# A change to a kernel

A Trainium2 kernel in raw Bass. Each change is traced through the code before it is run; then its result is given, and at the end why.

## The inputs

From the reference program:

~~~python
D_MODEL = 1024
BATCH = 1
SEQ = 256
DEPTH = 2
DEC_BATCH = 8
DEC_SEQ = 1
PAST_LEN = 2048
PAGE_SIZE = 128
SSM_HEAD_DIM = 64
SSM_INNER = D_MODEL
SSM_HEADS = SSM_INNER // SSM_HEAD_DIM
SSM_GROUPS = 2
SSM_STATE = 128
CONV_WIDTH = 4
CONV_DIM = SSM_INNER + 2 * SSM_GROUPS * SSM_STATE
SSD_CHUNK = 128
CMLP_WIDTH = D_MODEL
CMLP_GROUPS = 8
CMLP_GROUP_DIM = CMLP_WIDTH // CMLP_GROUPS
CMLP_CHUNK = 128
FFN_DIM = 2816
N_EXPERTS = 8
TOP_K = 2
EPS = 1e-6
IN_SIZES = (SSM_INNER, CONV_DIM, SSM_HEADS, CMLP_WIDTH, CMLP_WIDTH, D_MODEL, D_MODEL)
IN_DIM = SSM_INNER + CONV_DIM + SSM_HEADS + 2 * CMLP_WIDTH + 2 * D_MODEL
kernel_name = 'hybrid_ssd_chunkmlp_moe_step'
~~~

The reference program's inputs, by name, type and shape:

~~~text
x_prompt: float32 [1, 256, 1024]
x_sample: float32 [8, 1, 1024]
state_ssm: float32 [2, 8, 16, 64, 128]
state_conv: float32 [2, 8, 3, 1536]
c_prompt: float32 [1, 1024]
c_sample: float32 [8, 1024]
w_mod: float32 [2, 1024, 6144]
b_mod: float32 [2, 6144]
mix_pre_g: float32 [2, 1024]
mix_post_g: float32 [2, 1024]
ffn_pre_g: float32 [2, 1024]
ffn_post_g: float32 [2, 1024]
w_in: float32 [2, 1024, 6672]
conv_w: float32 [2, 4, 1536]
conv_b: float32 [2, 1536]
dt_bias: float32 [2, 16]
a_log: float32 [2, 16]
d_skip: float32 [2, 16]
ssm_norm_g: float32 [2, 1024]
w_ssd_out: float32 [2, 1024, 1024]
cmlp_ln_g: float32 [2, 1024]
cmlp_ln_b: float32 [2, 1024]
w_spatial: float32 [2, 8, 128, 128]
b_spatial: float32 [2, 8, 128]
w_cmlp_out: float32 [2, 1024, 1024]
w_o: float32 [2, 1024, 1024]
ffn_wg: float32 [1, 1024, 2816]
ffn_wu: float32 [1, 1024, 2816]
ffn_wd: float32 [1, 2816, 1024]
router_w: float32 [1, 1024, 8]
router_b: float32 [1, 8]
exp_wg: float32 [1, 8, 1024, 2816]
exp_wu: float32 [1, 8, 1024, 2816]
exp_wd: float32 [1, 8, 2816, 1024]
~~~

## The kernel

This version passes the check below. Parts that the changes do not touch are left out, as marked.

~~~python
from contextlib import ExitStack
import concourse.bass as bass
from concourse import mybir
F32 = mybir.dt.float32
F32R = mybir.dt.float32r
ALU = mybir.AluOpType
ACT = mybir.ActivationFunctionType
AX = mybir.AxisListType
P = 128
# ... lines 10 to 17 stand in the diff
tok_turned tok_ready x_tok b_tok xdt_ready bt_ready cb_ready cbm_ready cumb_ready seg_ready ce_exp
last_ready wend_arg wend_ready mix_exp mix_ready ce_ready xw_ready y_part y_taken st_part st_ready
st_turned st_copied st_out
bc_turned bc_ready bc_spread s_in0 s_in1 s_new s_out0 s_out1 samp_used samp_done
# ... lines 22 to 27 left out
def hybrid_ssd_chunkmlp_moe_step(nc, A, O):
    D = A["x_prompt"].shape[2]
    S = A["x_prompt"].shape[1]
    B = A["x_sample"].shape[0]
    L = A["w_in"].shape[0]
    T = S + B
    KT = D // P
# ... lines 35 to 37 left out
    CD = A["conv_w"].shape[2]
    CT = CD // P
    CK = A["conv_w"].shape[1]
    G = (CD - D) // (2 * NS)
    R = H // G
    F = A["ffn_wg"].shape[2]
    FT = F // P
    E = A["exp_wg"].shape[1]
    Q = 128
# ... lines 47 to 52 stand in the diff
    for name in ("u", "v", "ga", "gb"):
        IN_COL[name] = at
        at += D
    IN_CHUNKS = {"xbc": CD // CW, "z": D // CW, "u": D // CW, "v": D // CW, "ga": D // CW, "gb": D // CW}
    KG = [(k, min(KT, FT - k)) for k in range(0, FT, KT)]
    N0, Q0 = {}, {}
    n = q = 0
    def phase(key, chunks, groups):
        nonlocal n, q
# ... lines 62 to 69 stand in the diff
            phase((name, l), k, k)
        for name in ("ssd_out", "cmlp_out", "w_o"):
            phase((name, l), KT // MT, KT // MT)
        for e in range(1 if l % 2 == 0 else E):
            phase(("gu", l, e), 2 * FT // MT, 2 * FT // MT)
            phase(("wd", l, e), len(KG) * KT // MT, KT // MT)
    EN = 2 * FT // MT + len(KG) * KT // MT
    EQ = 2 * FT // MT + KT // MT
    ROWS = {}
    at = 0
    for name, rows in (("b_mod", 6 * KT), ("mix_pre_g", KT), ("mix_post_g", KT), ("ffn_pre_g", KT),
                       ("ffn_post_g", KT), ("conv_w", CK * CT), ("conv_b", CT), ("ssm_norm_g", KT),
                       ("cmlp_ln_g", KT), ("cmlp_ln_b", KT)):
        ROWS[name] = (at, rows)
        at += rows
    NROW = at
    RT = -(-NROW // P)
    assert ROWS["conv_b"][0] == P
    ctx = ExitStack()
# ... lines 89 to 97 stand in the diff
        xlo = sb("xlo", [P, KT, T], F32R)
        rs = sb("rs", [P, 2, T])
        ident = sb("ident", [P, P])
        ones = sb("ones", [P, P])
        tri = sb("tri", [P, P])
        earlier = sb("earlier", [P, E, E])
# ... lines 104 to 111 stand in the diff
        rw = sb("rw", [P, KT, E])
        rb = sb("rb", [1, E])
        spb = sb("spb", [KT, L, Q])
        w00 = sb("w00", [KT, L])
# ... lines 116 to 120 left out
        sgb = sb("sgb", [P, KT, T], F32, mixer)
# ... lines 122 to 141 left out
        ysm = sb("ysm", [P, KT, B], F32, mixer)
        tmp = sb("tmp", [P, CT, B], F32, mixer)
        diag = sb("diag", [KT, 2, KT], F32, mixer)
# ... lines 145 to 150 stand in the diff
        sg = sb("sg", [P, MT, T], F32, ffn)
        gu = sb("gu", [P, MT, T], F32, ffn)
        cbc = sb("cbc", [P, E, T], F32, ffn)
        lg = sb("lg", [P, 3, E], F32, ffn)
        cmp_ = sb("cmp_", [P, E, E], F32, ffn)
        eqm = sb("eqm", [P, E, E], F32, ffn)
        rank = sb("rank", [P, 3, E], F32, ffn)
        top = sb("top", [P, 3, 8], F32, ffn)
# ... lines 159 to 165 stand in the diff
        tail = ce[:, :, :].rearrange("p h q -> p (h q)")
        sring = ce[:, :, :].rearrange("p (s k) n -> p s k n", s=2)
        sprod = xw[:, :].rearrange("p (k n) -> p k n", k=KT)
        hst = mix[:, 0:KT, :]
        vtok = mix[:, :, :].rearrange("p (c g) q -> p c (g q)", c=NQ)
        wsp = ce[:, 0:KT, :]
        wT = xdt[:, :].rearrange("p (g q) -> p g q", g=KT)
        acc = ctx.enter_context(nc.psum_tensor("acc", [P, 4, 512], F32))
# ... lines 174 to 180 stand in the diff
        block = ctx.enter_context(nc.Block())
        def row(name, l, k=None):
            r0, rows = ROWS[name]
            return PT[:, l, r0:r0 + rows] if k is None else PT[:, l, r0 + k:r0 + k + 1]
        def bc(ap, axis, shape):
            return ap.unsqueeze(axis).to_broadcast(shape)
        def loop(eng, count, body, peel=0):
# ... lines 188 to 228 stand in the diff
            ins.then_inc(sem["w_used"], 1)
        def pe_phase(pe, key, count, hi, lo, cols, peel=0):
            n0, q0 = N0[key], Q0[key]
            def body(i):
                for c in range(2):
                    if not (isinstance(i, int) and q0 + c + 2 * i < 2):
                        pe.wait_ge(acc_free[(q0 + c) % 2], (q0 + c) // 2 + i)
                    products(pe, n0 + c + 2 * i, (n0 + c) % 2, (q0 + c) % 2, True, True, hi, lo, cols)
            loop(pe, count // 2, body, peel)
        def act_phase(act, key, count, epilogue=None, peel=0):
            n0, q0 = N0[key], Q0[key]
            def body(i):
                for c in range(2):
                    split_hi(act, n0 + c + 1, i)
                    if epilogue:
                        act.wait_ge(sem["w_used"], n0 + c + 1 + 2 * i)
                        pair = (q0 + c) % 2
                        epilogue(i, c, acc[:, 2 * pair:2 * pair + 2, 0:T]).then_inc(acc_free[pair], 1)
            loop(act, count // 2, body, peel)
        def dve_phase(dve, key, count, epilogue=None, peel=0, cols=T):
            n0, q0 = N0[key], Q0[key]
            def body(i):
                for c in range(2):
                    split_lo(dve, n0 + c + 1, i)
                    if epilogue:
                        dve.wait_ge(sem["w_used"], n0 + c + 1 + 2 * i)
                        pair = (q0 + c) % 2
                        epilogue(i, c, acc[:, 2 * pair:2 * pair + 2, 0:cols]).then_inc(acc_free[pair], 1)
            loop(dve, count // 2, body, peel)
        def xs(part):
            return lambda k: part[:, k, :]
# ... lines 260 to 266 stand in the diff
                load(sp, n, n % 2, H, A["w_in"][l].rearrange("(k p) m -> p k m", p=P)[:, :, D + CD:D + CD + H])
                for name in ("z", "u", "v", "ga", "gb"):
                    load_phase(sp, (name, l), A["w_in"][l], IN_COL[name], IN_CHUNKS[name])
                for name, w in (("ssd_out", A["w_ssd_out"]), ("cmlp_out", A["w_cmlp_out"]), ("w_o", A["w_o"])):
                    load_phase(sp, (name, l), w[l], 0, KT // MT)
                def expert(e, wg, wu, wd):
                    n0 = N0["gu", l, 0]
# ... lines 274 to 281 left out
                    n1 = N0["wd", l, 0]
# ... lines 283 to 293 left out
                else:
                    with sp.Fori(0, E) as e:
                        expert(e, A["exp_wg"][l // 2, e], A["exp_wu"][l // 2, e], A["exp_wd"][l // 2, e])
        @block.gpsimd
        def _(pool):
            pool.wait_ge(sem["ctok_zero"], 1)
            pool.dma_start(ctok[0:1, :], A["c_prompt"]).then_inc(sem["c_in"], 16)
            pool.dma_start(ctok[1:1 + B, :], A["c_sample"]).then_inc(sem["c_in"], 16)
            pool.memset(ident[:, :], 0.0).then_inc(sem["ident_zero"], 1)
            pool.memset(tri[:, :], 1.0).then_inc(sem["ident_zero"], 1)
            pool.memset(spread[:, :], 1.0).then_inc(sem["ident_zero"], 1)
            pool.memset(earlier[:, :, :], 1.0).then_inc(sem["ident_zero"], 1)
            pool.wait_ge(sem["ident_zero"], 4)
            pool.affine_select(out=ident[:, :], in_=ident[:, :], compare_op=ALU.not_equal, fill=1.0, base=0,
                               pattern=[[-1, P]], channel_multiplier=1).then_inc(sem["consts"], 1)
            pool.affine_select(out=tri[:, :], in_=tri[:, :], compare_op=ALU.is_ge, fill=0.0, base=0,
                               pattern=[[1, P]], channel_multiplier=-1).then_inc(sem["consts"], 1)
            pool.affine_select(out=spread[:, :], in_=spread[:, :], compare_op=ALU.is_ge, fill=0.0, base=0,
                               pattern=[[1, D]], channel_multiplier=-HD).then_inc(sem["consts"], 1)
            pool.wait_ge(sem["consts"], 3)
            pool.affine_select(out=spread[:, :], in_=spread[:, :], compare_op=ALU.is_ge, fill=0.0, base=HD - 1,
# ... lines 315 to 320 stand in the diff
                           else A["vectors"][name][l].rearrange("(c p) -> c p", p=P))
                    c0 = (l * RT + r0 // P) * P
                    pool.dma_start(ptok[r0 % P:r0 % P + rows, c0:c0 + P], src).then_inc(sem["params_in"], 16)
            for l in range(L):
                pool.dma_start(stok[0:B * (CK - 1), l * CD:(l + 1) * CD],
                               A["state_conv"][l].rearrange("b k c -> (b k) c")).then_inc(sem["states_in"], 16)
            for c in range(NQ):
                pool.dma_start(xtok[:, c * D:(c + 1) * D], A["x_prompt"][0, c * Q:(c + 1) * Q, :]).then_inc(sem["x_in"], 16)
            pool.dma_start(xtok[0:B, NQ * D:(NQ + 1) * D], A["x_sample"][:, 0, :]).then_inc(sem["x_in"], 16)
            for k, v in enumerate((A["dt_bias"], A["a_log"], A["d_skip"])):
                pool.dma_start(headp[:, k, :], v.rearrange("l h -> h l"), allow_slow_non_contiguous=True).then_inc(sem["sp_in"], 16)
            pool.dma_start(spb[:, :, :], A["b_spatial"].rearrange("l g q -> g l q")).then_inc(sem["sp_in"], 16)
            for l in range(L):
                pool.dma_start(w00[:, l:l + 1], A["w_spatial"][l, :, 0, 0:1], allow_slow_non_contiguous=True).then_inc(sem["sp_in"], 16)
            pool.dma_start(rw[:, :, :], A["router_w"][0].rearrange("(k p) e -> p k e", p=P)).then_inc(sem["route_in"], 16)
            pool.dma_start(rb[:, :], A["router_b"]).then_inc(sem["route_in"], 16)
            pool.dma_start(O["conv_s"][:, :, 0:CK - 2, :], A["state_conv"][:, :, 1:CK - 1, :]).then_inc(sem["conv_keep"], 16)
            for l in range(L):
# ... lines 339 to 345 left out
                pool.wait_ge(sem["y_part"], (l + 1) * NQ)
# ... lines 347 to 360 left out
                pool.dma_start(wsp, A["w_spatial"][l].rearrange("g t s -> t g s")).then_inc(sem["w_sp_in"], 16)
# ... lines 362 to 366 left out
            pool.dma_start(O["y_s"][:, 0, :], xtok[0:B, NQ * D:(NQ + 1) * D]).then_inc(sem["y_out"], 16)
            pool.wait_ge(sem["y_out"], 16 * (NQ + 1))
            pool.wait_ge(sem["conv_keep"], 16)
            pool.wait_ge(sem["tail_out"], 32 * L)
            pool.wait_ge(sem["st_out"], 16 * L)
            for s in range(2):
                pool.wait_ge(s_out[s], 8 * L * B)
            pool.wait_ge(sem["vs_out"], 16 * L)
        @block.tensor
        def _(pe):
            def sum_tiles(v, src, out, k0=0, k1=KT):
                for k in range(k0, k1):
                    ins = pe.matmul(out, ones[:, :], src[:, k, :], start=k == k0, stop=k == k1 - 1)
                return ins
# ... lines 381 to 387 stand in the diff
            ins.then_inc(sem["c_turned"], 1)
            pe.wait_ge(sem["params_in"], 16 * L * len(ROWS))
            for l in range(L):
                for r in range(RT):
                    rows = min(P, NROW - r * P)
                    c0 = (l * RT + r) * P
                    ins = pe.transpose(ms[:, 1, l * NROW + r * P:l * NROW + r * P + rows], ptok[0:rows, c0:c0 + P],
                                       ident[0:rows, 0:rows])
            ins.then_inc(sem["params_turned"], 1)
            SR = B * (CK - 1)
            pe.wait_ge(sem["states_in"], 16 * L)
# ... lines 399 to 402 left out
            ins.then_inc(sem["state_turned"], 1)
            pe.wait_ge(sem["x_in"], 16 * (NQ + 1))
            pe.wait_ge(sem["state_ready"], 1)
            pe.wait_ge(sem["params_ready"], 1)
            pe.wait_ge(sem["c_lo"], 1)
            for c in range(NQ + 1):
                rows = Q if c < NQ else B
                if c >= 2:
                    pe.wait_ge(sem["x_ready"], c - 1)
                for k in range(KT):
                    bank = 2 * (c % 2) + k // 4
# ... lines 414 to 426 stand in the diff
                for name in ("z", "u", "v", "ga", "gb"):
                    pe_phase(pe, (name, l), IN_CHUNKS[name], xs(xhi), xs(xlo), T)
                for k in range(CT):
                    ins = pe.transpose(ms[0:CK - 1 + B, k // 4, (k % 4) * P:(k % 4 + 1) * P],
                                       xrawv[:, k, S:S + CK - 1 + B], ident[:, :])
# ... lines 432 to 480 left out
                pe.wait_ge(sem["st_ready"], (l + 1) * NQ)
                pe.wait_ge(sem["y_taken"], (l + 1) * NQ)
# ... lines 483 to 514 left out
                for c in range(NQ):
                    if c:
                        pe.wait_ge(sem["v_tok_ready"], l * NQ + c)
# ... lines 518 to 522 left out
                pe.wait_ge(sem["v_tok_ready"], (l + 1) * NQ)
# ... lines 524 to 562 left out
                def expert(e):
                    n0, q0 = N0["gu", l, 0], Q0["gu", l, 0]
                    def gates(i):
                        for c in range(2):
                            pe.wait_ge(acc_free[(q0 + c) % 2], (q0 + c) // 2 + i + EQ // 2 * e)
# ... lines 568 to 571 left out
                    n1, q1 = N0["wd", l, 0], Q0["wd", l, 0]
                    def downs(i):
                        for g in range(2):
                            pair = (q1 + g) % 2
                            pe.wait_ge(acc_free[pair], (q1 + g) // 2 + i + EQ // 2 * e)
                            for s, (k0, nk) in enumerate(KG):
                                pe.wait_ge(acc_free[(q0 + 1) % 2], (q0 + 1) // 2 + (k0 + nk) // MT + EQ // 2 * e)
# ... lines 579 to 590 left out
            pe.wait_ge(sem["x_ready"], 3 + 2 * L)
# ... lines 592 to 600 left out
        def _(act):
            def norm_sq(v, src):
                act.activation(hf[:, :, :], src[:, :, :], ACT.Square).then_inc(sem["sq_ready"], 1)
            def norm_rs(v):
                act.wait_ge(sem["inv_ready"], v)
                act.activation(rs[:, 0, :], rs[:, 0, :], ACT.Sqrt).then_inc(sem["rs_ready"], 1)
            def hi_of_x(v, src):
                act.activation(xhi[:, :, :], src[:, :, :], ACT.Copy).then_inc(sem["xs_hi"], 1)
# ... lines 609 to 624 stand in the diff
                hi_of_x(5 * l + 1, hf)
                S3 = CK - 1
                act_phase(act, ("xbc", l), IN_CHUNKS["xbc"], lambda i, c, banks: act.activation(
                    xrawv[:, bass.ds(4 * i + 2 * c, 2), S3:S3 + T], banks, ACT.Copy))
                split_hi(act, N0["dt", l] + 1, 0)
# ... lines 630 to 635 stand in the diff
                act.activation(tail[0:CK - 1 + B, 0:CD], msf[0:CK - 1 + B, 0:CD], ACT.Copy).then_inc(sem["tail_ready"], 1)
                act.wait_ge(sem["conv_done"], l + 1)
                act.activation(xc[:, :], xc[:, :], ACT.Silu).then_inc(sem["xc_ready"], 1)
# ... lines 639 to 643 left out
                act.activation(spx[:, :, :], ms[:, 3, 0:KT * (2 * B + 1)].rearrange("p (k c) -> p k c", k=KT),
                               ACT.Copy).then_inc(sem["spread_copied"], 1)
                for c in range(NQ):
# ... lines 647 to 660 left out
                    if c == 0:
                        act.wait_ge(sem["st_part"], v + 1)
                        act.activation(hT[:, :], msf[:, 1024:2048], ACT.Copy).then_inc(sem["st_ready"], 1)
                act.wait_ge(sem["st_turned"], l + 1)
                act.activation(hst.rearrange("p k n -> p (k n)"), msf[:, 0:1024], ACT.Copy).then_inc(sem["st_copied"], 1)
                act.wait_ge(sem["bc_turned"], l + 1)
                act.activation(bct[:, :], ms[0:B, 2, :], ACT.Copy).then_inc(sem["bc_ready"], 1)
# ... lines 668 to 679 left out
                act.activation(xw[0:B, :], msf[0:B, 0:D], ACT.Copy).then_inc(sem["vs_copied"], 1)
                act.wait_ge(sem["st_out"], 16 * (l + 1))
                for c in range(NQ):
                    act.wait_ge(sem["v_tok"], l * NQ + c + 1)
                    act.activation(vtok[:, c, :], msf[:, 0:D], ACT.Copy).then_inc(sem["v_tok_ready"], 1)
# ... lines 685 to 688 left out
                act.wait_ge(sem["w_used"], N0["cmlp_out", l])
# ... lines 690 to 695 left out
                act.wait_ge(acc_free[0], Q0["gu", l, 0] // 2 + Q0["gu", l, 0] % 2)
                act.wait_ge(acc_free[1], Q0["gu", l, 0] // 2)
                norm_sq(4 * l + 2, zs)
                norm_rs(4 * l + 2)
                act.wait_ge(sem["x_ready"], 4 + 2 * l)
# ... lines 701 to 705 left out
                if l % 2:
# ... lines 707 to 710 left out
                    act.activation(comb[:, :], ms[0:E, 2, 0:T], ACT.Copy).then_inc(sem["combine_ready"], 1)
                    for e in range(E):
                        act.wait_ge(sem["combine_spread"], e + 1)
                        act.activation(cbc[:, e, :], ms[:, e % 4, 0:T], ACT.Copy).then_inc(sem["combine_spread_ready"], 1)
# ... lines 715 to 746 stand in the diff
                    with act.Fori(0, E - 1) as e:
                        expert(e, 1 + FT // MT, False)
                    expert(E - 1, 1 + FT // MT, True)
                act.wait_ge(acc_free[0], Q0["wd", l, 0] // 2 + (KT // MT // 2) + (EQ // 2 * (E - 1) if l % 2 else 0)
                            + (Q0["wd", l, 0] % 2))
                act.wait_ge(acc_free[1], Q0["wd", l, 0] // 2 + (KT // MT // 2) + (EQ // 2 * (E - 1) if l % 2 else 0))
                norm_sq(4 * l + 4, facc)
                norm_rs(4 * l + 4)
                if l < L - 1:
                    act.wait_ge(sem["x_ready"], 5 + 2 * l)
        @block.vector
        def _(dve):
# ... lines 759 to 774 left out
            def modulated(l, k, v, hv):
# ... lines 776 to 782 left out
                dve.tensor_tensor(hf[:, :, S:T], hf[:, :, S:T], sh[:, :, 1:1 + B], ALU.add).then_inc(sem["h_ready"], 1)
            def add_normed(l, k, v, src):
                norm_inv(v)
                dve.wait_ge(sem["rs_ready"], v)
                then(dve.tensor_tensor(src[:, :, :], src[:, :, :], bc(rs[:, 0, :], 1, [P, KT, T]), ALU.mult))
                g = mod[:, l, (3 * k + 2) * KT:(3 * k + 3) * KT, :]
                for t in range(KT):
                    dve.scalar_tensor_tensor(out=x[:, t, 0:S], in0=src[:, t, 0:S], scalar=g[:, t, 0:1],
                                             in1=x[:, t, 0:S], op0=ALU.mult, op1=ALU.add)
# ... lines 792 to 806 stand in the diff
            for c in range(NQ + 1):
                rows = Q if c < NQ else B
                dve.wait_ge(sem["x_turned"], c + 1)
                b0 = 2 * (c % 2)
# ... lines 811 to 824 stand in the diff
                    g = mod[:, l, (3 * k + 2) * KT:(3 * k + 3) * KT, :]
                    dve.scalar_tensor_tensor(out=sc, in0=sc, scalar=1.0, in1=bc(row(pre, l), 2, [P, KT, NC]),
                                             op0=ALU.add, op1=ALU.mult)
# ... lines 828 to 833 stand in the diff
                ins = dve.memset(xrawv[:, :, 0:CK - 1], 0.0)
                then(ins)
                dve_phase(dve, ("xbc", l), IN_CHUNKS["xbc"])
                n, q = N0["dt", l], Q0["dt", l]
                split_lo(dve, n + 1, 0)
                dve.wait_ge(sem["w_used"], n + 1)
                dve.tensor_scalar(dth[:, 1, :], acc[0:H, 2 * (q % 2), 0:T], headp[:, 0, l:l + 1], None, ALU.add) \
                    .then_inc(acc_free[q % 2], 1)
                for name in ("z", "u", "v", "ga", "gb"):
                    dve_phase(dve, (name, l), IN_CHUNKS[name])
                for k in range(CK):
                    for t in range(CT):
                        src = xrawv[:, t, k:k + S]
# ... lines 847 to 861 left out
                dve.tensor_tensor(xs_, xs_, bc(row("conv_b", l), 2, [P, CT, B]), ALU.add).then_inc(sem["conv_done"], 1)
# ... lines 863 to 883 left out
                for c in range(NQ):
# ... lines 885 to 890 left out
                    dve.tensor_tensor(xdt[:, :].rearrange("p (h d) -> p h d", h=H),
                                      msf[:, 0:D].rearrange("p (h d) -> p h d", h=H),
                                      bc(tokp[:, 1, :], 2, [P, H, HD]), ALU.mult).then_inc(sem["xdt_ready"], 1)
                    dve.wait_ge(sem["cb_ready"], v + 1)
                    dve.tensor_tensor(cbm[:, :, :], ms[:, 3, 0:G * Q].rearrange("p (g q) -> p g q", g=G),
                                      bc(tri[:, :], 1, [P, G, Q]), ALU.mult).then_inc(sem["cbm_ready"], 1)
                    dve.wait_ge(sem["cumb_ready"], v + 1)
                    last = ms[:, :, :].rearrange("p b (h q) -> p (b h) q", q=Q)[:, :, Q - 1]
                    then(dve.tensor_copy(lastc[:, :], last))
                    dve.tensor_tensor(wend[:, :], lastc[:, :], tokp[:, 0, :], ALU.subtract).then_inc(sem["wend_arg"], 1)
# ... lines 901 to 906 left out
                    dve.tensor_tensor(xw[:, :].rearrange("p (h d) -> p h d", h=H),
                                      xdt[:, :].rearrange("p (h d) -> p h d", h=H),
                                      bc(wend[:, :], 2, [P, H, HD]), ALU.mult).then_inc(sem["xw_ready"], 1)
# ... lines 910 to 928 left out
                    if c:
# ... lines 930 to 933 left out
                        dve.tensor_tensor(hT[:, :], hT[:, :], msf[:, 1024:2048], ALU.add).then_inc(sem["st_ready"], 1)
                then(dve.tensor_tensor(dtx[:, :, :], xcv[:, 0:KT, S:T], spx[:, :, B:2 * B], ALU.mult))
                for b in range(B):
# ... lines 937 to 950 left out
                    dve.tensor_tensor(Sb, Sb, sprod, ALU.add).then_inc(sem["s_new"], 1)
                    dve.wait_ge(sem["s_new"], l * B + b + 1)
                    then(dve.tensor_tensor(Pv, Sv, bcast(G), ALU.mult))
                    dve.tensor_reduce(ysm[:, :, b], sprod, AX.X, ALU.add).then_inc(sem["samp_used"], 1)
# ... lines 955 to 984 left out
                dve.wait_ge(sem["sp_in"], 16 * (4 + L))
# ... lines 986 to 989 left out
                dve.tensor_tensor(wT, msf[:, 1024:2048].rearrange("p (g q) -> p g q", g=KT),
                                  bc(tri[:, :], 1, [P, KT, Q]), ALU.mult).then_inc(sem["w_ready"], 1)
# ... lines 992 to 997 left out
                for c in range(NQ):
                    dve.wait_ge(sem["sp_out"], l * NQ + c + 1)
# ... lines 1000 to 1005 left out
                for p in range(2):
                    dve.wait_ge(acc_free[p], (Q0["w_o", l] + 1 - p) // 2)
                dve.tensor_tensor(hf[:, :, :], sga[:, :, :], sgb[:, :, :], ALU.add).then_inc(sem["merged"], 1)
# ... lines 1009 to 1011 left out
                dve.wait_ge(sem["x_ready"], 4 + 2 * l)
# ... lines 1013 to 1015 left out
                if l % 2:
# ... lines 1017 to 1035 left out
                    dve.tensor_tensor(rank[:, :, :], rank[:, :, :], bc(rsum[:, :], 2, [P, 3, E]), ALU.mult) \
# ... lines 1037 to 1039 left out
                    dve.memset(facc[:, :, :], 0.0).then_inc(sem["gu_ready"], 1)
                    dve.wait_ge(sem["gu_ready"], 1)
                else:
                    then(dve.memset(facc[:, :, :], 0.0))
# ... lines 1044 to 1058 stand in the diff
                        if gated:
                            dve.tensor_tensor(sg[:, :, :], sg[:, :, :], cbc[:, bass.ds(e, 1), :].to_broadcast([P, MT, T]),
                                              ALU.mult).then_inc(sem["sg_ready"], 1)
                            dve.wait_ge(sem["sg_ready"], 1 + i + FT // MT * e)
                        dve.tensor_tensor(gu[:, :, :], sg[:, :, :], up, ALU.mult).then_inc(sem["gu_ready"], 1)
                        dve.wait_ge(sem["g_hi"], gb + 1 + i + FT // MT * e)
                        dve.tensor_tensor(glo[:, bass.ds(2 * i, 2), :], gu[:, :, :],
                                          ghi[:, bass.ds(2 * i, 2), :].bitcast(F32), ALU.subtract) \
                            .then_inc(acc_free[pair], 1)
                    with dve.Fori(0, FT // MT) as i:
                        gates(i)
                    n1, q1 = N0["wd", l, 0], Q0["wd", l, 0]
                    C = 2 * len(KG)
                    def downs(i, last=False):
                        for g in range(2):
# ... lines 1074 to 1080 stand in the diff
                            dve.tensor_tensor(f, f, acc[:, 2 * pair:2 * pair + 2, 0:T], ALU.add) \
                                .then_inc(acc_free[pair], 1)
                    if last:
                        downs(0)
                        downs(1, True)
                    else:
                        with dve.Fori(0, KT // MT // 2) as i:
# ... lines 1088 to 1095 left out
                dve.wait_ge(sem["x_ready"], 5 + 2 * l)
# ... lines 1097 to 1129 left out
~~~

## The check

Each version is built for the chip and then run in the instruction-level simulator with its race detector on. The run must end, and the outputs must be finite and agree with the reference within bounds. A version can fail by a data race, a semaphore race, a deadlock, NaN or inf, wrong values, a read of memory that it has not written, or a refusal by the build. The simulator fills memory that was never written with NaN and refuses most reads of bytes that still belong to an earlier tile. The race detector takes semaphore waits and drains, with what follows from them, as order. Queue order serves between TensorE's matmuls and transposes, except in the row-tile case below; on another engine it does not order a compute instruction's write after an earlier compute instruction's read, whatever the distance. It also counts as data races, when nothing orders them, two engines on one PSUM bank and 32-partition quadrant, reads included; two matmuls from different row tiles of one tiling mode into one bank and quadrant; and two Pool instructions in which different Q7 cores both read or both write the same 16 partitions, the cores being counted from each operand's start partition. A wait on an engine's compute instruction covers its earlier compute instructions. Most reads of SBUF or PSUM bytes last written under another tensor's name are refused, padding included.

## Change 1, to the kernel above

~~~diff
--- before.py
+++ after.py
@@ -10,8 +10,8 @@
 MT = 2
 CW = MT * P
 SEMAPHORES = """params_in ctok_zero c_in x_in states_in ident_zero consts ones_ready
-c_silu c_turned c_hi c_lo params_turned params_ready state_turned state_ready x_turned x_ready
-raw_full0 raw_full1 hi_ready lo_ready w_used acc_free0 acc_free1
+c_silu c_turned cst_zero c_hi c_lo mt_ready folded mod_added params_turned params_ready state_turned state_ready x_turned x_ready
+raw_full0 raw_full1 raw_full2 hi_ready lo_ready w_used acc_free0 acc_free1
 sq_ready ssq_ready inv_ready rs_ready h_ready xs_hi xs_lo mod_ready a_exp
 conv_done xc_ready tail_turned tail_ready tail_out
 dt_biased dt_abs dt_exp dt_ready a_scaled cum_ready samp_decay spread_ready spread_copied
@@ -47,6 +47,8 @@
     NQ = S // Q
     EPS = 1e-6
     NC = B + 2
+    CL = 32
+    R3 = 3
     assert D == 1024 and T % 2 == 0 and NS == P and 2 * HD == P and F % CW == 0 and NQ == 2 and B == E == 8
     IN_COL = {"xbc": D, "z": 0}
     at = D + CD + H
@@ -62,8 +64,8 @@
         N0[key], Q0[key] = n, q
         n += chunks
         q += groups
-    for l in range(L):
-        phase(("mod", l), 6 * KT // MT, 6 * KT // MT)
+    phase("mod", L * 6 * KT // MT, 0)
+    M3 = n // R3
     for l in range(L):
         for name in ("xbc", "dt", "z", "u", "v", "ga", "gb"):
             k = IN_CHUNKS.get(name, 1)
@@ -89,9 +91,9 @@
     with ctx:
         def sb(name, shape, dt=F32, where=ctx):
             return where.enter_context(nc.sbuf_tensor(name, shape, dt))
-        raw = sb("raw", [P, 2, KT, CW])
-        whi = sb("whi", [P, 2, KT, CW], F32R)
-        wlo = sb("wlo", [P, 2, KT, CW], F32R)
+        raw01 = sb("raw01", [P, 2, KT, CW])
+        whi01 = sb("whi01", [P, 2, KT, CW], F32R)
+        wlo01 = sb("wlo01", [P, 2, KT, CW], F32R)
         x = sb("x", [P, KT, T])
         hf = sb("hf", [P, KT, T])
         xhi = sb("xhi", [P, KT, T], F32R)
@@ -104,8 +106,7 @@
         spread = sb("spread", [H, D])
         PT = sb("PT", [P, L, NROW])
         mod = sb("mod", [P, L, 6 * KT, NC])
-        chi = sb("chi", [P, KT, NC], F32R)
-        clo = sb("clo", [P, KT, NC], F32R)
+        fold = sb("fold", [CL + NC, NC])
         stT = sb("stT", [P, L, CT, B * (CK - 1)])
         headp = sb("headp", [H, 3, L])
         expa = sb("expa", [H, L])
@@ -145,6 +146,10 @@
         spc = sb("spc", [P, 2, KT], F32, mixer)
         mixer.close()
         ffn = ExitStack()
+        raw2 = sb("raw2", [P, KT, CW], F32, ffn)
+        whi2 = sb("whi2", [P, KT, CW], F32R, ffn)
+        wlo2 = sb("wlo2", [P, KT, CW], F32R, ffn)
+        cst = sb("cst", [P, KT, P], F32R, ffn)
         ghi = sb("ghi", [P, FT, T], F32R, ffn)
         glo = sb("glo", [P, FT, T], F32R, ffn)
         facc = sb("facc", [P, KT, T], F32, ffn)
@@ -159,7 +164,13 @@
         rsum = sb("rsum", [P, 3], F32, ffn)
         comb = sb("comb", [E, T], F32, ffn)
         ffn.close()
+        raw = [raw01[:, 0], raw01[:, 1], raw2[:, :, :]]
+        whi = [whi01[:, 0], whi01[:, 1], whi2[:, :, :]]
+        wlo = [wlo01[:, 0], wlo01[:, 1], wlo2[:, :, :]]
         ctok = xdt
+        mtok = sgb[:, :, :].rearrange("p k t -> p (k t)")[:, 0:R3 * CW].rearrange("p (s c) -> p s c", s=R3)
+        bmod = sgb[:, :, :].rearrange("p k t -> p (k t)")[:, R3 * CW:R3 * CW + L * 6 * KT]
+        modf = mod[:, :, :, :].rearrange("p l r c -> p (l r) c")
         ptok = mix[:, :, :].rearrange("p h q -> p (h q)")
         stok = xc
         xtok = xraw
@@ -174,7 +185,7 @@
         ms = ctx.enter_context(nc.psum_tensor("ms", [P, 4, 512], F32))
         msf = ms[:, :, :].rearrange("p b n -> p (b n)")
         sem = {s: ctx.enter_context(nc.semaphore(s)) for s in SEMAPHORES}
-        raw_full = [sem["raw_full0"], sem["raw_full1"]]
+        raw_full = [sem["raw_full0"], sem["raw_full1"], sem["raw_full2"]]
         acc_free = [sem["acc_free0"], sem["acc_free1"]]
         s_in = [sem["s_in0"], sem["s_in1"]]
         s_out = [sem["s_out0"], sem["s_out1"]]
@@ -188,41 +199,38 @@
             for i in range(peel):
                 body(i)
             if count > peel:
-                with eng.Fori(peel, count) as i:
-                    body(i)
+                with eng.Fori(0, count - peel) as i:
+                    body(i + peel)
         def load(sp, n, slot, dst_cols, src, nk=KT):
             sp.wait_ge(sem["lo_ready"], n - 1)
-            sp.dma_start(raw[:, slot, 0:nk, 0:dst_cols], src).then_inc(raw_full[slot], 16)
-        def load_phase(sp, key, w, col0, count, peel=0):
+            sp.dma_start(raw[slot][:, 0:nk, 0:dst_cols], src).then_inc(raw_full[slot], 16)
+        def landed(base):
+            return 16 * (M3 + (base - N0["xbc", 0]) // 2 + 1)
+        def load_phase(sp, key, w, col0, count):
             n0 = N0[key]
             wv = w.rearrange("(k p) m -> p k m", p=P)
             def body(i):
                 for c in range(2):
-                    a = col0 + CW * c + 2 * CW * i
-                    a = a if isinstance(i, int) else sp.snap(a)
-                    if isinstance(i, int) and n0 + c + 2 * i < 2:
-                        sp.dma_start(raw[:, c, :, :], wv[:, :, a:a + CW]).then_inc(raw_full[c], 16)
-                    else:
-                        load(sp, n0 + c + 2 * i, (n0 + c) % 2, CW, wv[:, :, bass.ds(a, CW)])
-            loop(sp, count // 2, body, peel)
-        def split_hi(act, base, i, step=2):
+                    a = sp.snap(col0 + CW * c + 2 * CW * i)
+                    load(sp, n0 + c + 2 * i, (n0 + c) % 2, CW, wv[:, :, bass.ds(a, CW)])
+            loop(sp, count // 2, body)
+        def split_hi(act, base, i, step=2, e=0):
             slot = base % 2
-            act.wait_ge(raw_full[slot], 16 * (base // 2 + 1) + 16 * (step // 2) * i)
-            if not (isinstance(i, int) and base + step * i < 2):
-                act.wait_ge(sem["w_used"], base - 1 + step * i)
-            act.activation(whi[:, slot, :, :], raw[:, slot, :, :], ACT.Copy).then_inc(sem["hi_ready"], 1)
-        def split_lo(dve, base, i, step=2):
+            act.wait_ge(raw_full[slot], landed(base) + 8 * step * i + 8 * EN * e)
+            act.wait_ge(sem["w_used"], base - 1 + step * i + EN * e)
+            act.activation(whi[slot], raw[slot], ACT.Copy).then_inc(sem["hi_ready"], 1)
+        def split_lo(dve, base, i, step=2, e=0):
             slot = base % 2
-            dve.wait_ge(sem["hi_ready"], base + 1 + step * i)
-            dve.tensor_tensor(wlo[:, slot, :, :], raw[:, slot, :, :], whi[:, slot, :, :].bitcast(F32),
-                              ALU.subtract).then_inc(sem["lo_ready"], 1)
+            dve.wait_ge(sem["hi_ready"], base + 1 + step * i + EN * e)
+            dve.tensor_tensor(wlo[slot], raw[slot], whi[slot].bitcast(F32), ALU.subtract) \
+                .then_inc(sem["lo_ready"], 1)
         def products(pe, n, slot, pair, first, last, hi, lo, cols, nk=KT, tiles=MT):
             pe.wait_ge(sem["lo_ready"], n + 1)
             for j in range(tiles):
                 out = acc[:, 2 * pair + j, 0:cols]
                 for k in range(nk):
-                    a = whi[:, slot, k, j * P:(j + 1) * P]
-                    b = wlo[:, slot, k, j * P:(j + 1) * P]
+                    a = whi[slot][:, k, j * P:(j + 1) * P]
+                    b = wlo[slot][:, k, j * P:(j + 1) * P]
                     pe.matmul(out, a, hi(k), start=first and k == 0, stop=False)
                     pe.matmul(out, a, lo(k), start=False, stop=False)
                     ins = pe.matmul(out, b, hi(k), start=False, stop=last and k == nk - 1)
@@ -260,7 +268,16 @@
         @block.sync
         def _(sp):
             for l in range(L):
-                load_phase(sp, ("mod", l), A["w_mod"][l], 0, 6 * KT // MT, peel=1 if l == 0 else 0)
+                wv = A["w_mod"][l].rearrange("(k p) m -> p k m", p=P)
+                per = 6 * KT // MT // R3
+                def body(i):
+                    for c in range(R3):
+                        a = sp.snap(R3 * CW * i + CW * c)
+                        if not (isinstance(i, int) and l == 0):
+                            sp.wait_ge(sem["lo_ready"], l * per * R3 + c - 2 + R3 * i)
+                        sp.dma_start(raw[c], wv[:, :, bass.ds(a, CW)]).then_inc(raw_full[c], 16)
+                loop(sp, per, body, 1 if l == 0 else 0)
+            sp.wait_ge(sem["lo_ready"], N0["xbc", 0])
             for l in range(L):
                 load_phase(sp, ("xbc", l), A["w_in"][l], IN_COL["xbc"], IN_CHUNKS["xbc"])
                 n = N0["dt", l]
@@ -315,6 +332,9 @@
                                pattern=[[-1, D]], channel_multiplier=HD).then_inc(sem["consts"], 1)
             pool.affine_select(out=earlier[:, :, :], in_=earlier[:, :, :], compare_op=ALU.is_gt, fill=0.0, base=0,
                                pattern=[[1, E], [-1, E]], channel_multiplier=0).then_inc(sem["consts"], 1)
+            pool.wait_ge(sem["consts"], 5)
+            pool.tensor_copy(fold[0:NC, :], ident[0:NC, 0:NC]).then_inc(sem["consts"], 1)
+            pool.tensor_copy(fold[CL:CL + NC, :], ident[CL:CL + NC, CL:CL + NC]).then_inc(sem["consts"], 1)
             for l in range(L):
                 for name, (r0, rows) in ROWS.items():
                     src = (A["conv_w"][l].rearrange("k (c p) -> (k c) p", p=P) if name == "conv_w"
@@ -381,7 +401,7 @@
             def norm(v):
                 pe.wait_ge(sem["sq_ready"], v)
                 sum_tiles(v, hf, ms[:, 0, 0:T]).then_inc(sem["ssq_ready"], 1)
-            pe.wait_ge(sem["consts"], 5)
+            pe.wait_ge(sem["consts"], 7)
             pe.wait_ge(sem["c_silu"], 1)
             for k in range(KT):
                 ins = pe.transpose(ms[:, 0, NC * k:NC * (k + 1)], ctok[0:NC, k * P:(k + 1) * P], ident[0:NC, 0:NC])
@@ -414,13 +434,33 @@
                     ins = pe.transpose(ms[:, bank, (k % 4) * P:(k % 4) * P + rows],
                                        xtok[0:rows, c * D + k * P:c * D + (k + 1) * P], ident[0:rows, 0:rows])
                 ins.then_inc(sem["x_turned"], 1)
-            for l in range(L):
-                pe_phase(pe, ("mod", l), 6 * KT // MT, lambda k: chi[:, k, :], lambda k: clo[:, k, :], NC,
-                         peel=1 if l == 0 else 0)
+            def fold_chunk(m, c):
+                pe.wait_ge(sem["mt_ready"], m + 1)
+                if not isinstance(m, int) or m >= R3:
+                    pe.wait_ge(sem["mod_added"], m - 2)
+                for j in range(MT):
+                    ins = pe.matmul(ms[:, c, j * NC:(j + 1) * NC], mtok[0:CL + NC, c, j * P:(j + 1) * P], fold[:, :],
+                                    start=True, stop=True)
+                ins.then_inc(sem["folded"], 1)
+            def mod_body(i):
+                for c in range(R3):
+                    peeled = isinstance(i, int)
+                    pe.wait_ge(sem["lo_ready"], c + 1 + R3 * i)
+                    if not peeled:
+                        pe.wait_ge(sem["mt_ready"], c - 2 + R3 * i)
+                    for k in range(KT):
+                        pe.matmul(acc[:, c, 0:CW], cst[:, k, :], whi[c][:, k, :], start=k == 0, stop=False)
+                        ins = pe.matmul(acc[:, c, 0:CW], cst[:, k, :], wlo[c][:, k, :], start=False, stop=k == KT - 1)
+                    ins.then_inc(sem["w_used"], 1)
+                    if not (peeled and c < 2):
+                        fold_chunk(R3 * i + c - 2, (c - 2) % R3)
+            loop(pe, N0["xbc", 0] // R3, mod_body, 1)
+            for m in (N0["xbc", 0] - 2, N0["xbc", 0] - 1):
+                fold_chunk(m, m % R3)
             for l in range(L):
                 norm(4 * l + 1)
                 pe.wait_ge(sem["xs_lo"], 5 * l + 1)
-                pe_phase(pe, ("xbc", l), IN_CHUNKS["xbc"], xs(xhi), xs(xlo), T)
+                pe_phase(pe, ("xbc", l), IN_CHUNKS["xbc"], xs(xhi), xs(xlo), T, peel=1 if l == 0 else 0)
                 n, q = N0["dt", l], Q0["dt", l]
                 pe.wait_ge(acc_free[q % 2], q // 2)
                 products(pe, n, n % 2, q % 2, True, True, xs(xhi), xs(xlo), T, tiles=1)
@@ -609,16 +649,39 @@
             act.wait_ge(sem["c_in"], 32)
             act.activation(ctok[0:NC, :], ctok[0:NC, :], ACT.Silu).then_inc(sem["c_silu"], 1)
             act.wait_ge(sem["c_turned"], 1)
-            act.activation(chi[:, :, :], ms[:, 0, 0:KT * NC].rearrange("p (k c) -> p k c", k=KT), ACT.Copy) \
+            act.wait_ge(sem["cst_zero"], 1)
+            act.activation(cst[:, :, 0:NC], ms[:, 0, 0:KT * NC].rearrange("p (k c) -> p k c", k=KT), ACT.Copy) \
                 .then_inc(sem["c_hi"], 1)
-            split_hi(act, 0, 0)
-            act_phase(act, ("mod", 0), 6 * KT // MT, peel=1)
-            act_phase(act, ("mod", 1), 6 * KT // MT)
+            def mod_rows(m, c):
+                act.wait_ge(sem["w_used"], m + 1)
+                if not isinstance(m, int) or m >= R3:
+                    act.wait_ge(sem["folded"], m - 2)
+                act.activation(mtok[0:CL + NC, c, :], acc[0:CL + NC, c, 0:CW], ACT.Copy).then_inc(sem["mt_ready"], 1)
+            NM = N0["xbc", 0]
+            def mod_body(i, last=False):
+                for c in range(R3):
+                    peeled = isinstance(i, int)
+                    if not (last and c == R3 - 1):
+                        s = (c + 1) % R3
+                        act.wait_ge(raw_full[s], 16 * ((c + 1) // R3 + 1) + 16 * i)
+                        if not (peeled and not last and c < 2):
+                            act.wait_ge(sem["w_used"], c - 1 + R3 * i)
+                        act.activation(whi[s], raw[s], ACT.Copy).then_inc(sem["hi_ready"], 1)
+                    if not (peeled and not last and c < 1):
+                        mod_rows(R3 * i + c - 1, (c - 1) % R3)
+            act.wait_ge(raw_full[0], 16)
+            act.activation(whi[0], raw[0], ACT.Copy).then_inc(sem["hi_ready"], 1)
+            mod_body(0)
+            with act.Fori(0, NM // R3 - 2) as i:
+                mod_body(i + 1)
+            mod_body(NM // R3 - 1, True)
+            mod_rows(NM - 1, (NM - 1) % R3)
             act.wait_ge(sem["sp_in"], 16 * (4 + L))
             act.activation(expa[:, :], headp[:, 1, :], ACT.Exp).then_inc(sem["a_exp"], 1)
             for l in range(L):
                 if l == 0:
                     act.wait_ge(sem["x_ready"], 3)
+                    split_hi(act, N0["xbc", 0], 0)
                 norm_sq(4 * l + 1, x)
                 norm_rs(4 * l + 1)
                 act.wait_ge(sem["h_ready"], 2 * l + 1)
@@ -630,6 +693,7 @@
                 for name, dst, fn in (("z", zs, ACT.Silu), ("u", ub, ACT.Gelu_apprx_tanh),
                                       ("v", vb, ACT.Gelu_apprx_tanh), ("ga", sga, ACT.Sigmoid),
                                       ("gb", sgb, ACT.Sigmoid)):
+                    act.preload_act_table(fn)
                     act_phase(act, (name, l), IN_CHUNKS[name], lambda i, c, banks, dst=dst, fn=fn: act.activation(
                         dst[:, bass.ds(4 * i + 2 * c, 2), :], banks, fn))
                 act.wait_ge(sem["tail_turned"], l + 1)
@@ -715,32 +779,28 @@
                 def expert(e, pairs_before, last):
                     n0, q0 = N0["gu", l, 0], Q0["gu", l, 0]
                     def gates(i):
-                        split_hi_at(n0 + 1, i, e)
+                        split_hi(act, n0 + 1, i, 2, e)
                         act.wait_ge(sem["w_used"], n0 + 1 + 2 * i + EN * e)
                         act.wait_ge(sem["gu_ready"], pairs_before + i + FT // MT * e)
                         act.activation(sg[:, :, :], acc[:, 2 * (q0 % 2):2 * (q0 % 2) + 2, 0:T], ACT.Silu) \
                             .then_inc(acc_free[q0 % 2], 1)
-                        split_hi_at(n0 + 2, i, e)
+                        split_hi(act, n0 + 2, i, 2, e)
                         act.wait_ge(sem["gu_ready"], pairs_before + 1 + i + FT // MT * e)
                         act.activation(ghi[:, bass.ds(2 * i, 2), :], gu[:, :, :], ACT.Copy).then_inc(sem["g_hi"], 1)
-                    def split_hi_at(base, i, e, per=2):
-                        slot = base % 2
-                        act.wait_ge(raw_full[slot], 16 * (base // 2 + 1) + 8 * per * i + 8 * EN * e)
-                        act.wait_ge(sem["w_used"], base - 1 + per * i + EN * e)
-                        act.activation(whi[:, slot, :, :], raw[:, slot, :, :], ACT.Copy).then_inc(sem["hi_ready"], 1)
                     with act.Fori(0, FT // MT) as i:
                         gates(i)
                     n1 = N0["wd", l, 0]
                     C = 2 * len(KG)
                     def downs(i, last=False):
                         for c in range(C - (1 if last else 0)):
-                            split_hi_at(n1 + c + 1, i, e, C)
+                            split_hi(act, n1 + c + 1, i, C, e)
                     if last:
                         downs(0)
                         downs(1, True)
                     else:
                         with act.Fori(0, KT // MT // 2) as i:
                             downs(i)
+                act.preload_act_table(ACT.Silu)
                 if l % 2 == 0:
                     expert(0, 1, False)
                 else:
@@ -792,15 +852,17 @@
                 then(dve.tensor_tensor(src[:, :, S:T], src[:, :, S:T], g[:, :, 1:1 + B], ALU.mult))
                 dve.tensor_tensor(x[:, :, S:T], x[:, :, S:T], src[:, :, S:T], ALU.add).then_inc(sem["x_ready"], 1)
             dve.memset(ctok[0:NC, :], 0.0).then_inc(sem["ctok_zero"], 1)
+            dve.memset(cst[:, :, :].bitcast(F32), 0.0).then_inc(sem["cst_zero"], 1)
             then(dve.memset(ones[:, :], 1.0))
             dve.wait_ge(sem["c_hi"], 1)
-            dve.tensor_tensor(clo[:, :, :], ms[:, 0, 0:KT * NC].rearrange("p (k c) -> p k c", k=KT),
-                              chi[:, :, :].bitcast(F32), ALU.subtract).then_inc(sem["c_lo"], 1)
-            split_lo(dve, 0, 0)
+            dve.tensor_tensor(cst[:, :, CL:CL + NC], ms[:, 0, 0:KT * NC].rearrange("p (k c) -> p k c", k=KT),
+                              cst[:, :, 0:NC].bitcast(F32), ALU.subtract).then_inc(sem["c_lo"], 1)
             dve.wait_ge(sem["params_turned"], 1)
             dve.tensor_copy(PT[:, :, :].rearrange("p l r -> p (l r)"), ms[:, 1, 0:L * NROW]) \
                 .then_inc(sem["params_ready"], 1)
             dve.wait_ge(sem["params_ready"], 1)
+            b0 = ROWS["b_mod"][0]
+            dve.tensor_copy(bmod.rearrange("p (l r) -> p l r", l=L), PT[:, :, b0:b0 + 6 * KT])
             dve.wait_ge(sem["state_turned"], 1)
             dve.tensor_copy(stT[:, :, :, :].rearrange("p l c r -> p l (c r)"), ms[:, 2:4, 0:CT * B * (CK - 1)]) \
                 .then_inc(sem["state_ready"], 1)
@@ -811,14 +873,29 @@
                 dve.tensor_copy(x[:, :, c * Q:c * Q + rows].rearrange("p (b k) t -> p b k t", b=2),
                                 ms[:, b0:b0 + 2, :].rearrange("p b (k t) -> p b k t", t=P)[:, :, :, 0:rows]) \
                     .then_inc(sem["x_ready"], 1)
-            for l in range(L):
-                b0 = ROWS["b_mod"][0]
-                dve_phase(dve, ("mod", l), 6 * KT // MT, lambda i, c, banks, l=l: dve.tensor_tensor(
-                    mod[:, l, bass.ds(4 * i + 2 * c, 2), :], banks,
-                    bc(PT[:, l, bass.ds(4 * i + 2 * c + b0, 2)], 2, [P, MT, NC]), ALU.add),
-                    peel=1 if l == 0 else 0, cols=NC)
-            dve.wait_ge(acc_free[0], 6 * KT // MT * L // 2)
-            dve.wait_ge(acc_free[1], 6 * KT // MT * L // 2)
+            NM = N0["xbc", 0]
+            def mod_lo(m, s):
+                dve.wait_ge(sem["hi_ready"], m + 1)
+                dve.tensor_tensor(wlo[s], raw[s], whi[s].bitcast(F32), ALU.subtract).then_inc(sem["lo_ready"], 1)
+            def mod_add(m, s):
+                dve.wait_ge(sem["folded"], m + 1)
+                c0 = MT * m if isinstance(m, int) else dve.snap(MT * m)
+                dve.tensor_tensor(modf[:, bass.ds(c0, MT), :], ms[:, s, 0:MT * NC].rearrange("p (j c) -> p j c", j=MT),
+                                  bc(bmod[:, bass.ds(c0, MT)], 2, [P, MT, NC]), ALU.add).then_inc(sem["mod_added"], 1)
+            def mod_body(i, last=False):
+                for c in range(R3):
+                    if not (last and c == R3 - 1):
+                        mod_lo(R3 * i + c + 1, (c + 1) % R3)
+                    if not isinstance(i, int) or last:
+                        mod_add(R3 * i + c - R3, c)
+            mod_lo(0, 0)
+            mod_body(0)
+            with dve.Fori(0, NM // R3 - 2) as i:
+                mod_body(i + 1)
+            mod_body(NM // R3 - 1, True)
+            for m in range(NM - R3, NM):
+                mod_add(m, m % R3)
+            dve.wait_ge(sem["mod_added"], NM)
             for l in range(L):
                 for k, (pre, post) in enumerate((("mix_pre_g", "mix_post_g"), ("ffn_pre_g", "ffn_post_g"))):
                     sc = mod[:, l, (3 * k + 1) * KT:(3 * k + 2) * KT, :]
@@ -828,6 +905,7 @@
                     ins = dve.tensor_tensor(g, g, bc(row(post, l), 2, [P, KT, NC]), ALU.mult)
             ins.then_inc(sem["mod_ready"], 1)
             dve.wait_ge(sem["mod_ready"], 1)
+            split_lo(dve, N0["xbc", 0], 0)
             for l in range(L):
                 modulated(l, 0, 4 * l + 1, 2 * l + 1)
                 lo_of_x(5 * l + 1, hf)
@@ -1044,15 +1122,10 @@
                 def expert(e, gated, last):
                     n0, q0 = N0["gu", l, 0], Q0["gu", l, 0]
                     gb = 0 if l % 2 == 0 else FT // MT
-                    def split_at(base, i, per=2):
-                        slot = base % 2
-                        dve.wait_ge(sem["hi_ready"], base + 1 + per * i + EN * e)
-                        dve.tensor_tensor(wlo[:, slot, :, :], raw[:, slot, :, :], whi[:, slot, :, :].bitcast(F32),
-                                          ALU.subtract).then_inc(sem["lo_ready"], 1)
                     def gates(i):
-                        split_at(n0 + 1, i)
+                        split_lo(dve, n0 + 1, i, 2, e)
                         pair = (q0 + 1) % 2
-                        split_at(n0 + 2, i)
+                        split_lo(dve, n0 + 2, i, 2, e)
                         dve.wait_ge(sem["w_used"], n0 + 2 + 2 * i + EN * e)
                         dve.wait_ge(acc_free[q0 % 2], q0 // 2 + 1 + i + EQ // 2 * e)
                         up = acc[:, 2 * pair:2 * pair + 2, 0:T]
@@ -1074,7 +1147,7 @@
                             for s in range(len(KG)):
                                 c = g * len(KG) + s
                                 if not (last and c == C - 1):
-                                    split_at(n1 + c + 1, i, C)
+                                    split_lo(dve, n1 + c + 1, i, C, e)
                             dve.wait_ge(sem["w_used"], n1 + g * len(KG) + len(KG) + C * i + EN * e)
                             pair = (q1 + g) % 2
                             f = facc[:, bass.ds(4 * i + 2 * g, 2), :]
~~~

### Trace

1. The hunks in order.
- Semaphores: adds `cst_zero`, `mt_ready`, `folded`, `mod_added`, `raw_full2`.
- Constants: CL = 32, R3 = 3. The mod phases become one of 48 chunks and 0 groups, so N0["xbc", 0] = 48, its Q0 = 0 and M3 = 16.
- Buffers: `raw01/whi01/wlo01` replace the pairs. `fold` [42, 10] replaces `chi` and `clo`. `raw2`, `whi2`, `wlo2` (8192 B each) and `cst` (4096 B) open the `ffn` stack.
- Views: `mtok` and `bmod` lie in `sgb`; `modf` lies over `mod`.
- `loop` starts Fori at 0 and adds the peel. `landed` counts loads. `split_hi` and `split_lo` take `e`.
- sync: three-slot mod loads, then a wait for `lo_ready` 48.
- Pool: two copies into `fold`. PE waits for `consts` 7.
- PE: `mod_body` into acc banks 0-2, and `fold_chunk` into ms banks 0-2.
- ACT: `cst` high half, `mod_rows`, and table preloads.
- DVE: `cst` memset and low half, `bmod` copy, `mod_lo`, `mod_add`, and `split_lo` for chunk 48.
- The expert helpers now call the shared split functions.

2. Load counts. The 48 mod chunks use slot m % 3, so each slot receives 16 loads, or 256. `landed(48)` = 16 * (16 + 0 + 1) = 272, the value after one further load of slot 0. `landed(49)` is also 272, on slot 1. `landed(50)` is 288. With step 2 the term is 8*2*i = 16i, one load of that slot per trip. For experts, 8 * EN * e matches the removed helper. These counts agree.

3. Can a load overwrite raw too early? Layer 0, i = 0 issues three loads without waits. Chunk 3 waits for `lo_ready` 0 + 0 - 2 + 3 = 1, which means chunk 0 was split. Layer 1 chunk 24 waits for 24 - 2 = 22, after chunk 21. Chunk 47 (c = 2, i = 7) waits for 45, after chunk 44. The DVE split itself follows `hi_ready`, so ACT's read is covered too. Chunk 48 waits for 48.

4. Can whi be overwritten while PE reads it? ACT prepares chunk 3 in `mod_body(0)`, c = 2, with `raw_full[0]` at 32 and `w_used` at 1, so chunk 0 is consumed. At c = 0, i = 1 it prepares chunk 4 with `w_used` 2. The last body prepares 46 (slot 1) with `w_used` 44 and 47 (slot 2) with 45. Then chunk 48 (slot 0) waits for `w_used` 47 and chunk 49 for 48. DVE writes wlo only after `hi_ready`, which carries the same order.

5. Can the acc/mtok/ms pipeline lock up or race? PE chunk 0 fills acc bank 0; ACT `mod_rows(0)` waits for `w_used` 1; PE folds 0 after its chunk 2. ACT has prepared high 2 before `mod_rows(0)`, and DVE has lows 1 to 3 in `mod_body(0)`. PE chunk 3 waits for `mt_ready` 1. ACT row 3 waits for `folded` 1. PE fold 3, after chunk 5, waits for `mod_added` 1; DVE runs low 4, add 0, low 5, so that arrives. A middle trip, i = 8: chunk 24 waits for `mt_ready` 22, then fold 22 for `mt_ready` 23 and `mod_added` 20; add 21 follows low 25. At the tail, DVE runs low 46, add 42, low 47, add 43, add 44, then adds 45 to 47. PE folds 46 and 47 after its loop. The cycle drains.

6. Does fold 0 write ms bank 0 while DVE still evacuates x from it? PE passed `lo_ready` for chunk 0, and `mod_lo(0)` stands after all three x copies in DVE's stream. That wait covers the copies. The reuse of acc by xbc also closes: PE waited for `mt_ready` 48 in the last fold.

7. Is `bmod` visible to `mod_add`? Its copy carries no increment. The later state copy increments `state_ready`, PE waits for it before the x transposes, and DVE waits for `x_turned`. Completion reaches DVE through PE. The range is 768 + 96 = 864 floats, inside `sgb`'s 8 * 264 = 2112.

8. Operands of the mod product. `dve.memset(cst[:, :, :].bitcast(F32), 0.0)` covers all 128 columns; ACT writes columns 0:10 after `cst_zero`, and DVE writes 32:42 after `c_hi`. The output therefore has defined rows 0:128: rows 10:32 are zero, rows 0:10 the high part and rows 32:42 the low part. ACT copies `acc[0:CL + NC, c, 0:CW]` to `mtok[0:42]`, so every partition of `mtok` that the fold reads is written under `sgb`.

9. Operands of the fold product. PE runs `pe.matmul(ms[:, c, ...], mtok[0:CL + NC, c, ...], fold[:, :], ...)`. Contraction runs over 42 partitions, so all of `fold` 0:42 by 0:10 is read as the moving operand. Who writes it? `fold` is a new name, so every writer must be in the diff:
`pool.tensor_copy(fold[0:NC, :], ident[0:NC, 0:NC])` writes partitions 0-9;
`pool.tensor_copy(fold[CL:CL + NC, :], ident[CL:CL + NC, CL:CL + NC])` writes partitions 32-41.
Partitions 10-31 have no writer. The Pool memsets cover ident, tri, spread and earlier; in the setup, DVE memsets ctok, cst and ones.

10. Could zeros in `mtok` rows 10:32 excuse it? The Trainium skill page "TensorE: Matmul & The Clock Gate" describes the moving operand as streamed whole through the array, each cell multiplying and adding. A zero weight does not stop the read, and zero times the NaN fill is NaN. `fold` is allocated in `ctx`, not in the reused region, so these bytes are simply unwritten. Fold 0, the first trip, meets this on every schedule. Waiting for `consts` 7 only orders the two partial copies.

11. Remaining places. Two Pool copies write disjoint partitions 0-9 and 32-41. The new ffn tensors take 28672 B at the mixer base, and `ghi` through `comb` shift upwards. The mixer tensors they lie over, in lines 116-120 and 122-141, are left out, so neither aliasing with the setup buffers nor the space total can be settled. The preloads of activation tables touch no data. Fold output is 2 * 10 columns in one bank, and reads `ms[:, s, 0:20]` match.

12. Weighing. The loads, ring slots, PSUM banks and counts hold in the printed lines. The certain fault is the read of `fold[10:32, :]`, at the first fold matmul, before any mod value exists. It should be met as a read of never-written memory. Should the tool report only the resulting NaN in ms and then mod, the symptom would be E, but the read comes first.

Verdict before the run: it reads memory that it has not written, or goes out of bounds (chance of passing: 4 in 100).

### Result

The version read memory that it had not written, or went out of bounds.

~~~text
RuntimeError: Attempt to read data for sbuf tensor fold (id: 21) accessed memory that's partially uninitialized
~~~

## Trying a fix

Steps 9 and 10 found it: the tensor `fold` of the message is the [42, 10] operand whose partitions 10-31 have no writer. The repair zeroes it before both copies. It also adds a `mod_added` wait: `norm(1)` could overwrite ms bank 0 before add 45 reads it.

~~~diff
--- before.py
+++ after.py
@@ -321,5 +321,6 @@
             pool.memset(spread[:, :], 1.0).then_inc(sem["ident_zero"], 1)
             pool.memset(earlier[:, :, :], 1.0).then_inc(sem["ident_zero"], 1)
-            pool.wait_ge(sem["ident_zero"], 4)
+            pool.memset(fold[:, :], 0.0).then_inc(sem["ident_zero"], 1)
+            pool.wait_ge(sem["ident_zero"], 5)
             pool.affine_select(out=ident[:, :], in_=ident[:, :], compare_op=ALU.not_equal, fill=1.0, base=0,
                                pattern=[[-1, P]], channel_multiplier=1).then_inc(sem["consts"], 1)
@@ -458,4 +459,5 @@
             for m in (N0["xbc", 0] - 2, N0["xbc", 0] - 1):
                 fold_chunk(m, m % R3)
+            pe.wait_ge(sem["mod_added"], N0["xbc", 0])
             for l in range(L):
                 norm(4 * l + 1)
~~~

The wait for five zeroings puts the memset before both copies, although different Q7 cores write partitions 32-41, and `consts` 7 carries all of it to PE. No space is added. The wait for `mod_added` 48 cannot lock up: adds 45 to 47 need only folds already issued. The chief risk is setup data in left-out mixer tensors under the new `ffn` buffers; a left-out wait on `ident_zero` is unlikely. Chance of passing: 85 in 100.

The patched version stopped with an error in the simulator.

~~~text
ValueError: sem-ge-reg wait on semaphore #115 (mod_added) compares with register PE_tmp_1137 = -1, which the hardware reads as unsigned 4294967295. A wait value must be between 0 and 2147483647.
~~~

### A second try, on top of the first

The run no longer reports `fold`: that fault is gone, and another that it hid shows. Semaphore `mod_added` is compared with register PE_tmp_1137 = -1. `loop(pe, N0["xbc", 0] // R3, mod_body, 1)` peels only i = 0, so the first Fori trip calls `mod_body` with i = 1. At c = 0 the fold is m = 3 * 1 + 0 - 2 = 1. As m is no int there, the guard in `fold_chunk` lets the wait through with m - 2 = -1. The ring needs no wait for m below 3. Peeling two trips makes folds 1 and 2 ints, which the guard skips; `peeled` must then mean i = 0 only, or trip 1 would lose folds and `mt_ready` waits. ACT's `mod_rows` starts its Fori at m = 2, whose wait is 0, so it needs no mending.

~~~diff
--- before.py
+++ after.py
@@ -446,5 +446,5 @@
             def mod_body(i):
                 for c in range(R3):
-                    peeled = isinstance(i, int)
+                    peeled = isinstance(i, int) and i == 0
                     pe.wait_ge(sem["lo_ready"], c + 1 + R3 * i)
                     if not peeled:
@@ -456,5 +456,5 @@
                     if not (peeled and c < 2):
                         fold_chunk(R3 * i + c - 2, (c - 2) % R3)
-            loop(pe, N0["xbc", 0] // R3, mod_body, 1)
+            loop(pe, N0["xbc", 0] // R3, mod_body, 2)
             for m in (N0["xbc", 0] - 2, N0["xbc", 0] - 1):
                 fold_chunk(m, m % R3)
~~~

The Fori now begins at i = 2, where the lowest fold is m = 4 and its wait 2. Trip 1 runs folds 1 to 3 with literal waits, fold 3 still waiting for `mod_added` 1, so the totals stay 48. The other register waits of the mod phase start at 0 or more: sync's `lo_ready` at 1, ACT's `folded` at 0, PE's `mt_ready` now at 4. What remains is a race later in the pipeline or an overlap with left-out mixer tensors. Chance of passing: 84 in 100.

The patched version passed the check.

The run confirms that the build and the check accept the three mends together; the patched version was not run on a chip. It cures the unwritten read and the negative wait. No run tested the `mod_added` wait for 48 alone, so the race it answers rests on the printed lines. It holds `norm(1)` behind add 47, although a wait for 46 would already cover add 45, the last read of `ms` bank 0. The tries rested on guesses about left-out lines, for `ident_zero` and for setup data in the mixer tensors.

## Why change 1 failed

The deciding rule of the first fault is the check's: an ordinary matmul's read of unwritten memory is refused, whatever multiplies it. Before the change `chi` and `clo` were each written whole.

The second rule comes from the second message: a register wait value must lie between 0 and 2147483647. The Python guard on `m` can skip the wait only where `m` is a Python int, so the first looped trip needs a value of at least 0 by itself. The old `pe_phase` waited for `(q0 + c) // 2 + i`, which is never negative.

On a chip (not run), `mtok` rows 10-31 are zero because `cst` is zeroed there. Finite leftovers in `fold` would add zero, while a leftover NaN or infinity would spoil every folded value of its column, so harm is unclear. The negative wait is different: read as unsigned, it asks for a count that 48 adds cannot reach, and PE would hang.

The trace in hindsight. Steps 9 and 10 decided the result, with the right cause. Step 12 is false: "The loads, ring slots, PSUM banks and counts hold in the printed lines". Two things break it.

The counts fail at fold 1. Step 5 checks PE's fold 3 and a middle trip, i = 8, but not fold 1, at c = 0 of the first looped trip, i = 1, where the wait for `mod_added` is -1. The second run showed this, so step 5's "The cycle drains" is false too.

Bank 0 of `ms` fails too. Fold 47 waits for `mod_added` 45, which covers adds 0 to 44. `mod_add(45)` reads `ms` bank 0, and the printed lines leave it unordered with `norm(1)`, which writes `ms[:, 0, 0:T]` after waiting only for `sq_ready`. No run reached this race unmended; the patched version closes it with a wait for 48.

Step 11 left aliasing and space open over left-out lines; the build reached simulation, which settles the space, and the patched version's pass speaks for the aliasing.

To carry over. When a change adds a matmul operand built from separate blocks, list the partitions written and compare them with the full contraction range read, since zeros in the other operand do not excuse a gap. When a wait's value depends on a loop variable, compute it at the first looped trip, where a Python guard no longer skips it. When a phase ends, check that the last reads of each PSUM bank are waited for before the next phase writes it.
